# A change to a kernel

A Trainium2 kernel in raw Bass. Each change is traced through the code before it is run; then its result is given, and at the end why.

## The inputs

From the reference program:

~~~python
D_MODEL = 1024
BATCH = 1
SEQ = 512
DEPTH = 1
CHUNK = 64
Q_BLOCK = 128
EPS = 1e-6
GLA_HEADS = 4
GLA_DK = D_MODEL // 2 // GLA_HEADS
GLA_DV = D_MODEL // GLA_HEADS
GLA_GATE_RANK = 16
GLA_GATE_TEMP = 16.0
DSA_HEADS = 8
DSA_HEAD_DIM = 128
IDX_HEADS = 8
IDX_DIM = 64
TOPK_MAX = 256
N_GROUPS = 4
EXPERTS_PER_GROUP = 8
N_EXPERTS = N_GROUPS * EXPERTS_PER_GROUP
TOP_K_EXPERTS = 2
EXPERT_HIDDEN = D_MODEL // 2
GLA_QK_W = GLA_HEADS * GLA_DK
GLA_V_W = GLA_HEADS * GLA_DV
DSA_W = DSA_HEADS * DSA_HEAD_DIM
IN_SPLITS = (GLA_QK_W, GLA_QK_W, GLA_V_W, GLA_GATE_RANK, GLA_V_W,
             DSA_W, DSA_W, DSA_W, IDX_HEADS * IDX_DIM, IDX_DIM, IDX_HEADS,
             D_MODEL, D_MODEL)
IN_WIDTH = sum(IN_SPLITS)
kernel_name = "hybrid_gla_dsa_hiermoe_block"
_drawn_inputs = setup_inputs
def setup_inputs(seed: int = 0) -> dict:
    key = jax.random.key(seed)
    ks = jax.random.split(key, 24)
    f32 = jnp.float32
    L, D, F = DEPTH, D_MODEL, EXPERT_HIDDEN
    def nrm(k, shape, scale):
        return jax.random.normal(k, shape, f32) * scale
    return {
        "x": nrm(ks[0], (BATCH, SEQ, D), 1.0),
        "norm1_g": 1.0 + nrm(ks[1], (L, D), 0.05),
        "w_in": nrm(ks[2], (L, D, IN_WIDTH), D ** -0.5),
        "gla_w_a2": nrm(ks[3], (L, GLA_GATE_RANK, GLA_QK_W), GLA_GATE_RANK ** -0.5),
        "gla_b_a": nrm(ks[4], (L, GLA_QK_W), 0.02),
        "gla_norm_g": 1.0 + nrm(ks[5], (L, GLA_DV), 0.05),
        "dsa_q_norm_g": 1.0 + nrm(ks[6], (L, DSA_HEAD_DIM), 0.05),
        "dsa_k_norm_g": 1.0 + nrm(ks[7], (L, DSA_HEAD_DIM), 0.05),
        "idx_k_ln_g": 1.0 + nrm(ks[8], (L, IDX_DIM), 0.05),
        "idx_k_ln_b": nrm(ks[9], (L, IDX_DIM), 0.02),
        "w_branch_gla": nrm(ks[10], (L, GLA_V_W, D), GLA_V_W ** -0.5),
        "w_branch_dsa": nrm(ks[11], (L, DSA_W, D), DSA_W ** -0.5),
        "w_out": nrm(ks[12], (L, D, D), D ** -0.5),
        "norm2_g": 1.0 + nrm(ks[13], (L, D), 0.05),
        "w_router_group": nrm(ks[14], (L, D, N_GROUPS), D ** -0.5),
        "b_router_group": nrm(ks[15], (L, N_GROUPS), 0.01),
        "w_router_expert": nrm(ks[16], (L, D, N_EXPERTS), D ** -0.5),
        "b_router_expert": nrm(ks[17], (L, N_EXPERTS), 0.01),
        "w_exp_gate": nrm(ks[18], (L, N_EXPERTS, D, F), D ** -0.5),
        "w_exp_up": nrm(ks[19], (L, N_EXPERTS, D, F), D ** -0.5),
        "w_exp_down": nrm(ks[20], (L, N_EXPERTS, F, D), F ** -0.5),
    }
def setup_inputs(seed=0):
    import zlib
    import numpy as np
    out = dict(_drawn_inputs(seed))
    spreads = {}
    factors = {'gla_b_a': 5.175,
     'dsa_q_norm_g': 3.841,
     'dsa_k_norm_g': 3.947,
     'idx_k_ln_b': 3.817,
     'b_router_group': 31.508,
     'b_router_expert': 5.509}
    for name, (base, spread) in spreads.items():
        noise = np.random.default_rng([zlib.crc32(name.encode()), seed]).standard_normal(out[name].shape)
        drawn = base * np.exp(spread * noise) if base else spread * noise
        out[name] = __import__('jax').numpy.asarray(drawn.astype(out[name].dtype))
    for name, factor in factors.items():
        out[name] = (out[name] * factor).astype(out[name].dtype)
    return out
~~~

## The kernel

This version passes the check below. Parts that the changes do not touch are left out, as marked.

~~~python
from contextlib import ExitStack
import numpy as np
import concourse.bass as bass
from concourse import mybir
ALU = mybir.AluOpType
ACT = mybir.ActivationFunctionType
F32 = mybir.dt.float32
F32R = mybir.dt.float32r
BF16 = mybir.dt.bfloat16
I32 = mybir.dt.int32
U32 = mybir.dt.uint32
AX = mybir.AxisListType.X
P = 128
CHUNK = 64
# ... lines 15 to 19 left out
WIDE = 64
NEG = -1.0e30
TAKEN = -3.0e38
PIECE = 4096
class Steps:
# ... lines 25 to 30 left out
    def settle(self, n=None):
        self.eng.wait_ge(self.sem, self.base + (self.n if n is None else n))
def encoder_block(nc, x, norm1_g, w_in, gla_w_a2, gla_b_a, gla_norm_g, dsa_q_norm_g, dsa_k_norm_g,
# ... lines 34 to 36 left out
    _, S, D = x.shape
# ... lines 38 to 43 left out
    ID = idx_k_ln_g.shape[1]
    G = w_router_group.shape[2]
    NE = w_router_expert.shape[2]
    EPG = NE // G
    F = w_exp_gate.shape[3]
    IH = (w_in.shape[2] - (2 * GH * DK + 2 * D + RANK + 3 * D + ID + 2 * D)) // (ID + 1)
    TOPK = min(TOPK_MAX, S // 4)
    T = S // P
    K = D // P
    NCH = S // CHUNK
    BLK = 512
    HALF = F // 2
# ... lines 56 to 63 left out
    PAIRS_E = NE // 2
    MAX_TILES = (S - 1) // SLOTS + 1
    xd = x[0].rearrange("(t p) d -> p t d", p=P)
    outd = out[0].rearrange("(t p) d -> p t d", p=P)
# ... lines 68 to 71 left out
    x2_rows = nc.dram_tensor("x2_rows", (S, D), F32).ap()
# ... lines 73 to 76 left out
    wdd = w_exp_down[0].rearrange("e (h p c) d -> e p h c d", h=2, c=2)
    with ExitStack() as ctx:
# ... lines 79 to 100 left out
        bank = [ctx.enter_context(nc.psum_tensor(f"bank{i}", [P, 512], F32)) for i in range(8)]
        def piece(i, n=1, words=None, off=0):
            return arena[:, i * PIECE + off:i * PIECE + off + (words or n * PIECE - off)]
        def piece_r(i, words=PIECE, off=0):
# ... lines 105 to 128 left out
        x2 = piece(10).rearrange("p (t d) -> p t d", t=T)
# ... lines 130 to 160 left out
        R = len(ring)
# ... lines 162 to 164 left out
        def wdn_half(e, h):
            return second_halves[e] if h == 1 and e < 2 else wdn[e % 3][:, h]
        def both_of(e):
            i, j = ring[2 * e % R], ring[(2 * e + 1) % R]
            a, b = min(i, j), max(i, j)
            both = arena[:, a * PIECE:(b + 1) * PIECE].rearrange("p (q w) -> p q w", w=PIECE)[:, ::(b - a), :]
            return both.rearrange("p q (k f) -> p q k f", k=K), int(i > j)
        def product_bank(e):
            return bank[{1: 6, NE - 1: 4}.get(e, 0)]
        def y_bank(e):
            return bank[{1: 3, NE - 1: 7}.get(e, 1)]
        def gate_half(e):
            return product_bank(e)[:, both_of(e)[1] * HALF:(both_of(e)[1] + 1) * HALF]
        def up_half(e):
            return product_bank(e)[:, (1 - both_of(e)[1]) * HALF:(2 - both_of(e)[1]) * HALF]
# ... lines 180 to 182 left out
        y_hi = [[piece_r(i, 512, at + 512 * hf) for hf in range(2)] for i, at in y_places]
        y_lo = [[piece_r(i, 512, at + 1024 + 512 * hf) for hf in range(2)] for i, at in y_places]
        pick = [piece_r(11, 512, at) for at in (3584, 1024)]
        m_pick = [piece_r(0, 512, 512 * hf) for hf in range(2)]
        m_scratch = piece(0, words=D, off=1024)
        rsg = m2(1024, 2 * TOP_E * T * NE).rearrange("p (k t v e) -> p k t v e", k=TOP_E, t=T, v=2)
        ident = sb("ident", [P, P])
        before = sb("before", [P, P], BF16)
# ... lines 191 to 193 left out
        eps = sb("eps", [P, 1])
        no_token = sb("no_token", [P, MORE, 2], I32)
        bias = [bias0, sb("bias1", [P, 2 * P]), bias2, sb("bias3", [P, 4 * P])]
        in_slot = bias[3][:, :].rearrange("p (t k r) -> p t k r", t=T, k=TOP_E)
# ... lines 198 to 204 stand in the diff
        lngb = sb("lngb", [ID, 2])
        wi = sb("wi", [P, T, IH])
        ms = sb("ms", [P, T])
        rs = sb("rs", [P, T])
# ... lines 209 to 224 left out
        slot_no = sb("slot_no", [P, WIDE])
# ... lines 226 to 246 left out
        idx_pair = sb("idx_pair", [P, PAIRS_E], I32)
        tok_pair = sb("tok_pair", [P, 2, PAIRS_E])
        row_more = sb("row_more", [P, 2], I32)
        tok_more = sb("tok_more", [P, 2])
        names = """setup_done g1_loaded wsm_loaded small_loaded ms_ready xn_ready xT_ready hT_hi_ready hT_lo_ready
# ... lines 252 to 254 left out
            qk_rms_ready qk_ready bias_ready a_ready a_abs a_exp la_ready suf_ready kd_ready kdec_ready
            ind_ready decay_ready kv_ready state_ready o_ready o_normed oT_ready AT_ready logit_ready
            lmax_ready prob_ready probn_ready pT_ready pT_evicted av_done BT_ready AT_used f_free f_ready mix_ready
            x_again low_mix_used x_out_ready x2_ready h2_ms x2_stored x2T_ps x2T_ready lg_ps lg_taken exps_in exps_out
            maskb_ready rank_ready counts_ready placed idx_ps idx_ready rsg_ready sel_ready last_sel_ready slot_sc_ps slot_sc_ready scattered_more table_zero
            small_w_ready own_ready xg_T he_ready gu_ready silu_ready hid_ready hidT_ps hidT_ready
            gu_part y_ready y_hi_ready y_lo_ready pick_ready comb_ps x_added
            m_w m_idx m_xg m_pick m_comb m_added
            wr_loaded rs_ready
            ki_std_ready ors_ready h2_rs gla_loaded m_sq m_root m_rs out_stored dve_s act_s pool_s""".split()
        s = {n: sem(n) for n in names}
        wout_lo_ready = [sem(f"wout_lo_ready{i}") for i in range(2)]
        acc_free = [sem(f"acc_free{i}") for i in range(2)]
        x_loaded = [sem(f"x_loaded{i}") for i in range(T)]
        w_loaded = [sem(f"w_loaded{i}") for i in range(8)]
        wgu_loaded = [sem(f"wgu_loaded{i}") for i in range(R)]
        wdn_loaded = [sem(f"wdn_loaded{i}") for i in range(3)]
# ... lines 272 to 274 left out
        N_IQ, N_GQ, N_GK, N_GV, N_GR, N_Q, N_DV, N_SA, N_END = [
# ... lines 276 to 278 left out
        def pair_places(pair):
            b, second = divmod(pair, 2)
            if b in (B_GK, B_GV + 1, B_GR + 1):
                return 2 * 3 + second, 2 * 4 + second
            if b == B_DV:
                return 2 * 10 + 1 - second, 2 * 8 + 1 - second
            if pair == 2 * B_SA:
                return 2 * 5 + 1, 2 * 8
            return 2 * 1 + second, 2 * 2 + second
# ... lines 288 to 305 left out
        split_behind = list(loads_behind)
# ... lines 307 to 309 left out
        ADMITTED = slice(P, S)
        def split_through(n):
            upto = n
            while upto < min(n + 4, Q_END - 1) and split_behind[upto + 1] <= n:
                upto += 1
            return upto
        SETUP_EPS, SETUP_WSM, SETUP_IDENT, SETUP_ALL, SETUP_TOKENS = 1, 2, 3, 4, 5
# ... lines 317 to 326 stand in the diff
        def wdn_loads(e):
            return 16 * (e // 3 + 3)
        def combined_in(e):
# ... lines 330 to 339 stand in the diff
        UNITS = H * T
        SMALL_DMAS = 9
        def first_rows_T(k):
            return bank[2 + k % 6][:, k // 6 * P:(k // 6 + 1) * P]
# ... lines 344 to 352 left out
        def _(sp):
# ... lines 354 to 359 left out
            with nc.allow_non_contiguous_dma(reason="a few narrow columns, once"):
# ... lines 361 to 402 left out
            for hf in range(2):
                sp.dma_start(wout_sb[hf], woutd[:, :, hf * BLK:(hf + 1) * BLK]).then_inc(s["wout_loaded"], 16)
# ... lines 405 to 409 left out
            def load_down(e):
                sp.dma_start(wdn[e % 3], wdd[e]).then_inc(wdn_loaded[e % 3], 16)
            def load_down_half(e, h, c=slice(0, 2)):
                sp.dma_start(wdn_half(e, h)[:, c, :], wdd[e][:, h, c, :]).then_inc(wdn_loaded[e % 3], 16)
# ... lines 414 to 421 left out
            sp.dma_start(x2, xd).then_inc(s["x_again"], 16)
            CHUNKS = slice(0, K), slice(0, K // 2), slice(K // 2, K)
            def load(u, ks=CHUNKS[0]):
# ... lines 425 to 428 left out
                sp.dma_start(w_place[u % R][:, ks, :], src[u // 2][:, ks, :]).then_inc(wgu_loaded[u % R], 16)
            def load_both(e, ks, u):
                sp.dma_start(w_place[2 * e % R][:, ks, :], wgd[e][:, ks, :]).then_inc(wgu_loaded[u % R], 16)
                sp.dma_start(w_place[(2 * e + 1) % R][:, ks, :], wud[e][:, ks, :]).then_inc(wgu_loaded[u % R], 16)
# ... lines 433 to 459 left out
            sp.wait_ge(s["gu_ready"], 1)
# ... lines 461 to 463 left out
            load(R + 2, CHUNKS[1])
            load(R + 3, CHUNKS[1])
            sp.wait_ge(s["gu_ready"], 2)
            load(R + 2, CHUNKS[2])
            load(R + 3, CHUNKS[2])
            for e in range(4, NE - 1):
                if e > 4:
                    sp.wait_ge(s["gu_ready"], e - 2)
# ... lines 472 to 478 left out
                if e == 4:
                    sp.wait_ge(s["y_ready"], 1)
                    load_down_half(3, 0)
                if e < NE - 2:
                    sp.wait_ge(s["y_ready"], e - 2)
                    if e == 4:
                        load_down_half(4, 0)
                    else:
                        load_down(e)
# ... lines 488 to 496 stand in the diff
                sp.wait_ge(s["y_ready"], NE)
                with sp.Fori(0, n_more) as t:
                    e = sp.value_load(own_i[0:1, bass.ds(t, 1)], min_val=0, max_val=NE - 1)
                    sp.wait_ge(s["y_ready"], t + NE)
                    sp.dma_start(w_place[0], expert(wgd, e)).then_inc(s["m_w"], 16)
# ... lines 502 to 510 stand in the diff
        @block.tensor
        def _(pe):
            mm, tr = nc.tensor.matmul, nc.tensor.transpose
# ... lines 514 to 516 left out
            def feature_pass(n, i):
# ... lines 518 to 523 left out
                cols = ADMITTED if n < N_GQ else slice(0, S)
                for k in range(K):
                    last = mm(bank[n % 2][:, cols], w[:, k, :], h[:, k, cols],
# ... lines 527 to 602 left out
            def index_logits(u):
                i, h = u // IH + 1, u % IH
                n, half = (i + 1) * P, slice(h % 2 * ID, h % 2 * ID + ID)
# ... lines 606 to 620 left out
            for n in range(N_GV, N_GR):
# ... lines 622 to 628 left out
                elif t < T:
# ... lines 630 to 635 left out
                    mm(bank[3][:, :], suffix[:, :], g_log, start=True, stop=True).then_inc(s["suf_ready"], 1)
# ... lines 637 to 644 left out
            def mean_square(j):
# ... lines 646 to 649 left out
                mm(bank[2][:, :], mean_m[:, :], sq_lo[j % 2], start=False, stop=True).then_inc(s["qk_ms_ready"], 1)
            def pair_kv(t, two):
# ... lines 652 to 658 left out
                for h in (2 * two, 2 * two + 1):
                    for c in range(2):
                        rows = slice(c * CHUNK, (c + 1) * CHUNK)
# ... lines 662 to 665 left out
            def pair_out(t):
# ... lines 667 to 669 left out
                for h in range(GH):
                    for c in range(2):
                        rows = slice(c * CHUNK, (c + 1) * CHUNK)
# ... lines 673 to 810 left out
            PASSES = (HIGH, LOW_MIX, LOW_W), (LOW_MIX, LOW_W, HIGH)
            def out_pass(n, i, ks):
                hf, t = divmod(n, T)
                m, w = ((mix_hi, wout_hi[hf]), (mix_lo, wout_hi[hf]), (mix_hi, wout_lo[hf]))[i]
                first, last_one = i == PASSES[hf][0], i == PASSES[hf][-1]
# ... lines 816 to 853 left out
            def first_rows(t, ks=range(K)):
# ... lines 855 to 858 left out
                if t == 0:
                    pe.wait_ge(s["x2_ready"], 2 * T if K - 1 in ks else T + 1)
# ... lines 861 to 876 left out
            for j in range(T):
                last = mm(bank[3][:, 0:NE], ones_b[:, :], mask_b[:, j, :],
# ... lines 879 to 884 left out
            def slot_scales():
                pe.wait_ge(s["rsg_ready"], 1)
                for t in range(T):
                    for k in range(TOP_E):
                        for half in range(2):
                            last = mm(bank[2][half * WIDE:(half + 1) * WIDE, 0:2 * NE], in_slot[:, t, k, :],
# ... lines 891 to 893 left out
            def gather_transposes(b, done, ks=range(K)):
                for k in ks:
                    last = tr(bank[4 + k // 4 * 3][:, k % 4 * P:(k % 4 + 1) * P],
# ... lines 897 to 918 stand in the diff
                                  halves[k // 2][:, k % 2, hf * 512:(hf + 1) * 512], start=(k == 0), stop=(k == F // P - 1))
                last.then_inc(done, 1)
            def combine_tile(onto, picked, hi, lo, t, done):
                mm(onto, picked[:, t * P:(t + 1) * P], hi, start=True, stop=False)
                mm(onto, picked[:, t * P:(t + 1) * P], lo, start=False, stop=True).then_inc(done, 1)
            def combine(tiles):
                for c in tiles:
                    p, j = divmod(c, TILES)
                    hf, t = divmod(j, T)
                    if t == 0:
                        pe.wait_ge(s["pick_ready"], 2 * p + hf + 1)
                        pe.wait_ge(s["y_lo_ready"], 4 * p + 4 if hf else 4 * p + 3)
# ... lines 931 to 963 stand in the diff
                gather_transposes(p % 2, s["xg_T"], ks)
            def transposes_of(e):
                pe.wait_ge(s["hid_ready"], e + 1)
                hidden_transposes(s["hidT_ps"])
            def down_of(e):
                pe.wait_ge(s["hidT_ready"], e + 1)
# ... lines 970 to 976 stand in the diff
            for e in range(2):
# ... lines 978 to 1000 stand in the diff
                    pe.wait_ge(s["m_w"], t * 48 + 48)
                    pe.wait_ge(s["he_ready"], t + (NE + 1))
                    gate_up(bank[0], both_of(0)[0], 0, s["gu_ready"])
                    pe.wait_ge(s["hid_ready"], t + (NE + 1))
                    hidden_transposes(s["hidT_ps"])
                    pe.wait_ge(s["hidT_ready"], t + (NE + 1))
                    down(bank[1], [wdn[0][:, h] for h in range(2)], 0, s["y_ready"])
                    pe.wait_ge(s["y_lo_ready"], t * 2 + (2 * NE + 2))
                    pe.wait_ge(s["m_pick"], t * 2 + 2)
                    for j in range(TILES):
                        hf, i = divmod(j, T)
                        if j >= 3:
# ... lines 1013 to 1019 stand in the diff
            act.wait_ge(s["setup_done"], SETUP_EPS)
            A(orr[:, 0:1], eps[:, 0:1], ACT.Sqrt)
            def square_rows(i, t):
# ... lines 1023 to 1025 left out
            def root_rows(i, t):
                act.wait_ge(s["ms_ready"], i + 1)
                A(ms[:, t:t + 1], ms[:, t:t + 1], ACT.Sqrt, bias=eps[:, 0:1]).then_inc(s["rs_ready"], 1)
            for i, t in enumerate((*LATER, 0)):
                square_rows(i, t)
                root_rows(i, t)
            done = [1]
            def split_hi(upto):
                while done[0] <= min(upto, Q_END - 1):
                    q = done[0]
# ... lines 1036 to 1038 left out
                    A(quarter(w_hi, q), quarter(w_raw, q), ACT.Copy).then_inc(s["whi_ready"], 1)
                    done[0] += 1
# ... lines 1041 to 1050 left out
            A(wsm_hi, wsm, ACT.Copy).then_inc(s["wsm_hi_ready"], 1)
# ... lines 1052 to 1059 left out
            for c in range(4):
# ... lines 1061 to 1063 left out
                A(qiT[:, c, ADMITTED], bank[n % 2][:, ADMITTED], ACT.Copy).then_inc(acc_free[n % 2], 1)
# ... lines 1065 to 1067 left out
                if c == 3:
                    act.wait_ge(s["ki_norm_step"], KI_VAR)
                    A(ki_raw[0:ID, :], bank[6][0:ID, :], ACT.Sqrt, bias=eps[0:ID, 0:1]).then_inc(s["ki_std_ready"], 1)
            def evict_tokens(n, first, dst, func=ACT.Copy):
                half, t = divmod(n - first, T)
                act.wait_ge(s["acc_ready"], n + 1)
                A(dst[:, t, half * BLK:(half + 1) * BLK], bank[n % 2][:, :], func).then_inc(acc_free[n % 2], 1)
# ... lines 1075 to 1088 left out
            def gate_log(t):
                act.wait_ge(s["a_abs"], t + 1)
                A(g_log, g_abs, ACT.Exp).then_inc(s["act_s"], 1)
                act.wait_ge(s["act_s"], t + 1)
                A(g_abs, g_log, ACT.Ln, bias=one[:, 0:1]).then_inc(s["a_exp"], 1)
# ... lines 1094 to 1110 left out
            def root(j):
# ... lines 1112 to 1114 left out
                A(rms[j % 2], bank[2][:, :], ACT.Sqrt, bias=eps[:, 0:1]).then_inc(s["qk_rms_ready"], 1)
            def evict_out(t, hf):
                act.wait_ge(s["oT_ready"], 2 * t + hf + 1)
                A(AT[:, 4 * hf:4 * hf + 4, t * P:(t + 1) * P],
                  bank[7][:, :].rearrange("p (k t) -> p k t", k=4), ACT.Copy).then_inc(s["AT_ready"], 1)
            for j in range(2 * H):
# ... lines 1121 to 1127 left out
                A(sq_hi[j % 2], sq[j % 2], ACT.Copy).then_inc(s["qk_sq_ready"], 1)
# ... lines 1129 to 1133 left out
                if r == 2:
# ... lines 1135 to 1138 left out
                    last.then_inc(s["act_s"], 1)
                    act.wait_ge(s["act_s"], T + t + 1)
                    A(ors[:, t, :], oms[:, t, :], ACT.Sqrt, bias=eps[:, 0:1]).then_inc(s["ors_ready"], 1)
# ... lines 1142 to 1155 left out
            def hi_of(dst, src, k, done_):
                A(dst[:, k], src[:, k], ACT.Copy).then_inc(s[done_], 1)
# ... lines 1158 to 1163 left out
            def evict_probT(u):
# ... lines 1165 to 1168 left out
                A(probT[u % 2][:, 0:n], bank[4 + u % 2][:, 0:n], ACT.Copy).then_inc(s["pT_evicted"], 1)
            def evict_head(h):
                act.wait_ge(s["av_done"], T * (h + 1))
                A(BT[:, h, :], bank[6 + h % 2][:, :], ACT.Copy).then_inc(s["BT_ready"], 1)
# ... lines 1173 to 1203 left out
            rows = x2_rows.rearrange("(t p) d -> p t d", p=P)
# ... lines 1205 to 1210 left out
            def root_of_x2(t):
                act.wait_ge(s["h2_ms"], T + t + 2)
                A(ms[:, t:t + 1], ms[:, t:t + 1], ACT.Sqrt, bias=ms_first[:, t:t + 1]).then_inc(s["h2_rs"], 1)
            def evict_x2T(t, hf):
                act.wait_ge(s["x2T_ps"], T * hf + t + 1)
                A(x2T[:, 4 * hf:4 * hf + 4, t * P:(t + 1) * P],
                  bank[hf][:, :].rearrange("p (k t) -> p k t", k=4), ACT.Copy).then_inc(s["x2T_ready"], 1)
# ... lines 1218 to 1220 left out
            A(ms_first[:, :], ms_first[:, :], ACT.Identity, bias=eps[:, 0:1]).then_inc(s["h2_ms"], 1)
            act.dma_start(rows[:, :, 0:BLK], x2[:, :, 0:BLK]).then_inc(s["x2_stored"], 16)
            for t in range(T):
                evict_x2T(t, 0)
            for t in range(T):
                act.wait_ge(s["x2_ready"], T + t + 1)
                evict_x2T(t, 1)
                act.dma_start(rows[:, t, BLK:D], x2[:, t, BLK:D]).then_inc(s["x2_stored"], 16)
# ... lines 1229 to 1233 left out
            def high_parts(onto, b, q, done):
                for hf in range(2):
                    half = (hf + q) % 2
                    rows = slice(half * WIDE, (half + 1) * WIDE)
                    A(y_hi[b][hf][rows, :], onto[rows, :], ACT.Copy).then_inc(done, 1)
            act.wait_ge(s["slot_sc_ready"], 1)
# ... lines 1240 to 1258 stand in the diff
                with act.Fori(0, n_more) as t:
                    act.wait_ge(s["m_xg"], t * 16 + 16)
                    A(m_scratch[0:WIDE, :], xg[0][0:WIDE, :], ACT.Square, scale=float(D) ** -0.5,
                      accum_out=m_ms[0:WIDE, :]).then_inc(s["m_sq"], 1)
                    act.wait_ge(s["m_sq"], t + 1)
                    A(m_ms[0:WIDE, :], m_ms[0:WIDE, :], ACT.Sqrt, bias=eps[0:WIDE, 0:1]).then_inc(s["m_root"], 1)
                    act.wait_ge(s["gu_ready"], t + (NE + 1))
                    act.wait_ge(s["m_rs"], t * 3 + 3)
                    A(silu_g, gate_half(0), ACT.Silu, scale=m_sc[:, 0:1]).then_inc(s["silu_ready"], 1)
                    act.wait_ge(s["hidT_ps"], t + (NE + 1))
                    A(hidT, bank[5][:, 0:HALF].rearrange("p (c h s) -> p c h s", c=2, h=2), ACT.Copy)\
# ... lines 1270 to 1283 stand in the diff
            st = Steps(dve, s["dve_s"])
            st.did(V.memset(gate_in[0:GATE_LO, :].bitcast(F32), 1.0))
            st.did(V.memset(gate_in[GATE_LO:GATE_HI_AGAIN, :].bitcast(F32), 0.0))
            st.did(V.memset(gate_in[GATE_HI_AGAIN:GATE_ROWS, :].bitcast(F32), 1.0))
# ... lines 1288 to 1292 left out
            def lo_of_rows(n, k, cols, picture):
                dve.wait_ge(s["hT_hi_ready"], n + k + 1)
                V.scalar_tensor_tensor(hT_lo[:, k, cols], picture, g1c[:, k:k + 1],
                                       hT_hi[:, k, cols].bitcast(F32), ALU.mult, ALU.subtract)\
                    .then_inc(s["hT_lo_ready"], 1)
            for i, t in enumerate(LATER):
# ... lines 1299 to 1304 left out
            V.tensor_tensor(wsm_lo, wsm, wsm_hi.bitcast(F32), ALU.subtract).then_inc(s["wsm_lo_ready"], 1)
# ... lines 1306 to 1335 left out
            for i in range(1, T):
                n = (i + 1) * P
                for h in range(IH):
# ... lines 1339 to 1342 left out
                    else:
                        dve.wait_ge(s["relu_used"], u)
                        V.scalar_tensor_tensor(bias[i][:, :], relu[u % 2][:, 0:n], wi[:, i, h:h + 1],
                                               bias[i][:, :], ALU.mult, ALU.add).then_inc(s["relu_used"], 1)
# ... lines 1347 to 1371 left out
            for t in range(T):
                dve.wait_ge(s["a_exp"], t + 1)
                st.settle()
                V.tensor_tensor(g_log, g_min, g_abs, ALU.subtract).then_inc(s["la_ready"], 1)
# ... lines 1376 to 1411 left out
            for n in range(N_GR, N_Q):
                half, t = divmod(n - N_GR, T)
# ... lines 1414 to 1477 left out
            V.engine_nop().then_inc(s["f_free"], 1)
# ... lines 1479 to 1494 left out
            for k in range(K):
                dve.wait_ge(s["wout_hi_ready"], k + 1)
                V.tensor_tensor(wout_lo[0][:, k, :], wout_sb[0][:, k, :], wout_hi[0][:, k, :].bitcast(F32),
                                ALU.subtract).then_inc(wout_lo_ready[0], 1)
            dve.wait_ge(s["x_again"], 16)
            def add(n):
                hf, t = divmod(n, T)
                dve.wait_ge(s["x_out_ready"], n + 1)
                V.tensor_tensor(x2[:, t, hf * BLK:(hf + 1) * BLK], bank[4 + n % 4][:, :],
                                x2[:, t, hf * BLK:(hf + 1) * BLK], ALU.add).then_inc(s["x2_ready"], 1)
# ... lines 1505 to 1559 left out
            def evict_gathered(q, done, g2=g2w):
# ... lines 1561 to 1565 left out
                last.then_inc(done, 1)
# ... lines 1567 to 1583 left out
            V.engine_nop().then_inc(s["exps_in"], 1)
# ... lines 1585 to 1656 left out
            def add_tile(j, picture):
                hf, t = divmod(j, T)
                return V.tensor_tensor(x2[:, t, hf * BLK:(hf + 1) * BLK], picture,
                                       x2[:, t, hf * BLK:(hf + 1) * BLK], ALU.add)
            def add_combined(tiles):
                for c in tiles:
                    dve.wait_ge(s["comb_ps"], c + 1)
                    if c >= TILES:
                        dve.wait_ge(s["x_added"], c - TILES + 1)
                    add_tile(c % TILES, bank[COMB_BANKS[c % 3]][:, :]).then_inc(s["x_added"], 1)
            def pick_tokens(p):
# ... lines 1668 to 1673 stand in the diff
                V.tensor_tensor(y_lo[b][hf][rows, :], onto[rows, :], y_hi[b][hf][rows, :].bitcast(F32), ALU.subtract)\
                    .then_inc(done, 1)
            def gated(e):
                dve.wait_ge(s["silu_ready"], e + 1)
                if e in (1, NE - 1):
                    dve.wait_ge(s["hidT_ps"], e)
                V.scalar_tensor_tensor(hid, up_half(e), slot_sc[:, 1, e:e + 1], silu_g,
                                       ALU.mult, ALU.mult).then_inc(s["hid_ready"], 1)
            def low_parts(e):
                for hf in range(2):
                    dve.wait_ge(s["y_hi_ready"], 2 * e + hf + 1)
                    low_part(y_bank(e), e // 2 % 2, e % 2, hf, s["y_lo_ready"])
            gated(0)
            gated(1)
            low_parts(0)
            dve.wait_ge(s["xg_T"], 2)
            for q in range(2):
                evict_gathered(q, s["he_ready"])
            low_parts(1)
            pick_tokens(0)
            for e in range(2, NE - 2):
                p, q = divmod(e, 2)
                gated(e)
                if p + 1 < PAIRS_E:
                    dve.wait_ge(s["xg_T"], p + 2)
                    evict_gathered(q, s["he_ready"])
                first, second, third = combined_in(e)
                add_combined(first + second + third)
# ... lines 1702 to 1720 stand in the diff
                    V.tensor_copy(tok_more[0:WIDE, 0:1], row_more[0:WIDE, 0:1])
                    V.tensor_copy(tok_more[WIDE:P, 1:2], row_more[WIDE:P, 0:1]).then_inc(s["m_rs"], 1)
                    dve.wait_ge(s["m_root"], t + 1)
                    V.reciprocal(m_sc[0:WIDE, 0:1], m_ms[0:WIDE, :])
                    V.reciprocal(m_sc[WIDE:P, 0:1], m_ms[0:WIDE, :]).then_inc(s["m_rs"], 1)
# ... lines 1726 to 1728 left out
                    for hf in range(2):
                        V.tensor_scalar(m_pick[hf], tok_iota, tok_more[:, hf:hf + 1], None, ALU.is_equal)\
                            .then_inc(s["m_pick"], 1)
# ... lines 1732 to 1735 left out
                    for hf in range(2):
                        dve.wait_ge(s["y_hi_ready"], t * 2 + (2 * NE + hf + 1))
                        low_part(bank[1], 0, 0, hf, s["y_lo_ready"])
                    for j in range(TILES):
# ... lines 1740 to 1749 stand in the diff
            st = Steps(pool, s["pool_s"])
            def step(instruction):
                st.did(instruction)
                st.settle()
# ... lines 1754 to 1761 left out
            ones_where(ident[:, :], 1.0, (0, 1, [[-1, P]]), (0, -1, [[1, P]]))
            pool.engine_nop().then_inc(s["setup_done"], 1)
# ... lines 1764 to 1779 left out
            def split_lo(first, end):
                for q in range(first, end):
                    pool.wait_ge(s["whi_ready"], q + 1)
                    Q.tensor_tensor(quarter(w_lo, q), quarter(w_raw, q), quarter(w_hi, q).bitcast(F32),
                                    ALU.subtract).then_inc(s["wlo_ready"], 1)
# ... lines 1785 to 1801 left out
            pool.engine_nop().then_inc(s["setup_done"], 1)
# ... lines 1803 to 1858 left out
            for k in range(K):
                pool.wait_ge(s["wout_hi_ready"], K + k + 1)
                Q.tensor_tensor(wout_lo[1][:, k, :], wout_sb[1][:, k, :], wout_hi[1][:, k, :].bitcast(F32),
                                ALU.subtract).then_inc(wout_lo_ready[1], 1)
            pool.wait_ge(s["table_zero"], 16)
            def scatter(entries, k, t, end, done):
                pool.indirect_dma_start(
                    out=row_token, out_offset=bass.IndirectOffsetOnAxis(ap=entries[:, k, t:t + 1], axis=0),
                    in_=entry[:, k, t, :], in_offset=None, bounds_check=end - 1, oob_is_err=False)\
                    .then_inc(done, 16)
# ... lines 1869 to 1880 left out
            def gather(sl, tokens, done):
                pool.indirect_dma_start(
                    out=xg[sl], out_offset=None, in_=x2_rows,
                    in_offset=bass.IndirectOffsetOnAxis(ap=tokens, axis=0),
                    bounds_check=S - 1, oob_is_err=False).then_inc(done, 16)
# ... lines 1886 to 1894 left out
            with pool.If(n_more > 0):
                pool.wait_ge(s["xg_T"], PAIRS_E)
# ... lines 1897 to 1901 left out
                for t in range(MORE):
                    with pool.If(n_more > t):
                        if t >= 1:
                            pool.wait_ge(s["xg_T"], PAIRS_E + t)
                            pool.wait_ge(s["m_sq"], t)
                            pool.wait_ge(s["m_rs"], 3 * t)
                        for half in range(2):
                            pool.dma_start(row_more[half * WIDE:half * WIDE + SLOTS, :],
                                           row_token[t * SLOTS:(t + 1) * SLOTS, :]).then_inc(s["m_idx"], 16)
                        pool.wait_ge(s["m_idx"], 32 * (t + 1))
# ... lines 1912 to 1930 left out
~~~

## The check

Each version is built for the chip and then run in the instruction-level simulator with its race detector on. The run must end, and the outputs must be finite and agree with the reference within bounds. A version can fail by a data race, a semaphore race, a deadlock, NaN or inf, wrong values, a read of memory that it has not written, or a refusal by the build. The simulator fills memory that was never written with NaN and refuses most reads of bytes that still belong to an earlier tile.

## Change 1, to the kernel above

~~~diff
--- before.py
+++ after.py
@@ -198,7 +198,10 @@
         tok_of = m2(2560, T * TOP_E * NE).rearrange("p (t k q e) -> p t k q e", t=T, k=TOP_E, q=2)
         silu_g = bias[1][:, :]
         hid = bias[3][:, 0:256]
-        hidT = bias[3][:, 256:512].rearrange("p (c h s) -> p c h s", c=2, h=2)
+        hidT, hidT_last = [columns.rearrange("p (c h s) -> p c h s", c=2, h=2)
+                           for columns in (bias[3][:, 256:512], piece(5, words=256))]
+        def hidT_of(e):
+            return hidT_last if e == NE - 1 else hidT
         tok_iota = sb("tok_iota", [P, S])[:, :]
         g1c = sb("g1c", [P, K])
         gqk = sb("gqk", [P, 2])
@@ -317,10 +320,18 @@
         KI_MEAN, KI_CEN, KI_SQ, KI_VAR = 1, 2, 3, 4
         TILES = 2 * T
         COMB_BANKS = (2, 3, 6)
-        COPIED = {3: 0, TILES - 1: 4}
+        COPIED = {1: 0, 3: 2, 5: 3}
+        LAST_BANKS = 6, 0, 1, 2, 4, 3, 5, 7
         ADDED = [j for j in range(TILES) if j not in COPIED]
         def last_added(j):
             return TILES * (PAIRS_E - 1) + ADDED.index(j) + 1
+        def last_copied(j):
+            return 2 * T + list(COPIED).index(j) + 1
+        ALL_ADDED, ALL_COPIED = last_added(ADDED[-1]), 2 * T + len(COPIED)
+        y_last = y_hi[(PAIRS_E - 1) % 2], y_lo[(PAIRS_E - 1) % 2]
+        def rows_of(e, hf):
+            half = (hf + e) % 2
+            return slice(half * WIDE, (half + 1) * WIDE), slice((1 - half) * WIDE, (2 - half) * WIDE)
         LOTS = {R: 4, R + 1: 4, R + 2: 2, R + 3: 2, 2 * NE - 4: 2, 2 * NE - 3: 2, 2 * NE - 2: 2, 2 * NE - 1: 2}
         def wgu_loads(u):
             return 16 * sum(LOTS.get(v, 1) for v in range(u % R, u + 1, R))
@@ -330,10 +341,7 @@
             p, q = divmod(e, 2)
             if p == 0:
                 return [], [], []
-            tiles = list(range(TILES * (p - 1), TILES * p))
-            if p == PAIRS_E - 1:
-                return ([], tiles[6:], []) if q else (tiles[:3], tiles[3:4], tiles[4:6])
-            tiles = tiles[T * q:T * q + T]
+            tiles = list(range(TILES * (p - 1), TILES * p))[T * q:T * q + T]
             first = 2 if q else 0
             return tiles[:first], tiles[first:first + 1], tiles[first + 1:]
         assert NE % 3 == 2 and NE % 2 == 0
@@ -488,9 +496,11 @@
             sp.wait_ge(s["gu_ready"], NE - 3)
             load_both(NE - 1, CHUNKS[1], 2 * NE - 2)
             load_both(NE - 1, CHUNKS[2], 2 * NE - 1)
-            for e in (NE - 2, NE - 1):
-                sp.wait_ge(s["y_ready"], e - 2)
-                load_down(e)
+            sp.wait_ge(s["y_ready"], NE - 4)
+            load_down(NE - 2)
+            sp.wait_ge(s["y_ready"], NE - 3)
+            for h in range(2):
+                load_down_half(NE - 1, h)
             sp.wait_ge(s["own_ready"], 1)
             n_more = sp.value_load(own_i[0:1, MORE:MORE + 1], min_val=0, max_val=MORE)
             with sp.If(n_more > 0):
@@ -502,9 +512,13 @@
                     sp.dma_start(w_place[1], expert(wud, e)).then_inc(s["m_w"], 16)
                     sp.dma_start(wdn[0], expert_down(e))\
                         .then_inc(s["m_w"], 16)
-            for j in ADDED:
+                    sp.wait_ge(s["m_added"], t * TILES + TILES)
+            for j in (1, 0, 3, 2, 5, 4, 6, 7):
                 hf, t = divmod(j, T)
-                sp.wait_ge(s["x_added"], last_added(j))
+                if j in COPIED:
+                    sp.wait_ge(s["act_s"], last_copied(j))
+                else:
+                    sp.wait_ge(s["x_added"], last_added(j))
                 sp.dma_start(outd[:, t, hf * BLK:(hf + 1) * BLK], x2[:, t, hf * BLK:(hf + 1) * BLK])\
                     .then_inc(s["out_stored"], 16)
             sp.wait_ge(s["out_stored"], 16 * TILES)
@@ -897,22 +911,23 @@
                               xg[b].rearrange("p (q k) -> p k q", k=K)[:, k, :], ident[:, :])
                 if K - 1 in ks:
                     last.then_inc(done, 1)
-            def gate_up(onto, both, q, done, parts=(), second_lot=None):
-                for k in range(K):
+            def gate_up(onto, both, q, done, parts=(), ks=range(K)):
+                for k in ks:
                     if k in parts:
                         last.then_inc(s["gu_part"], 1)
-                    if k == K // 2 and second_lot is not None:
-                        pe.wait_ge(*second_lot)
                     for hf in range(2):
                         last = mm(onto[hf * WIDE:(hf + 1) * WIDE, :], hTe[q][:, k, :],
                                   both[:, :, k, hf * HALF:(hf + 1) * HALF], start=(k == 0), stop=(k == K - 1))
-                last.then_inc(done, 1)
+                if K - 1 in ks:
+                    last.then_inc(done, 1)
             def hidden_transposes(done):
                 for c in range(2):
                     last = tr(bank[5][:, c * P:(c + 1) * P], hid.rearrange("p (q c) -> p c q", c=2)[:, c, :], ident[:, :])
                 last.then_inc(done, 1)
-            def down(onto, halves, q, done):
+            def down(onto, halves, q, done, hidT=hidT, second_lot=None):
                 for k in range(F // P):
+                    if k == F // P // 2 and second_lot is not None:
+                        pe.wait_ge(*second_lot)
                     for hf in range(2):
                         half = (hf + q) % 2
                         last = mm(onto[half * WIDE:(half + 1) * WIDE, :], hidT[:, k % 2, k // 2, :],
@@ -931,33 +946,47 @@
                     if c >= 3:
                         pe.wait_ge(s["x_added"], c - 2)
                     combine_tile(bank[COMB_BANKS[c % 3]][:, :], pick[hf], y_hi[p % 2][hf], y_lo[p % 2][hf], t, s["comb_ps"])
+            def keep(j):
+                hf, t = divmod(j, T)
+                mm(bank[LAST_BANKS[j]][:, :], ident[:, :], x2[:, t, hf * BLK:(hf + 1) * BLK], start=True, stop=False)
+            def last_part(j, q):
+                hf, t = divmod(j, T)
+                return mm(bank[LAST_BANKS[j]][:, :], pick[q][:, t * P:(t + 1) * P], y_last[q][hf],
+                          start=(q == 0 and j not in COPIED), stop=(q == 1))
             def combine_last():
-                p = PAIRS_E - 1
-                pe.wait_ge(s["x_added"], TILES * p)
-                for j, b in COPIED.items():
-                    hf, t = divmod(j, T)
-                    mm(bank[b][:, :], ident[:, :], x2[:, t, hf * BLK:(hf + 1) * BLK], start=True, stop=False)
-                for j in range(TILES):
-                    hf, t = divmod(j, T)
-                    if t == 0:
-                        pe.wait_ge(s["pick_ready"], 2 * p + hf + 1)
-                        pe.wait_ge(s["y_lo_ready"], 4 * p + 4 if hf else 4 * p + 3)
-                    b = COPIED[j] if j in COPIED else COMB_BANKS[ADDED.index(j) % 3]
-                    if j not in COPIED and ADDED.index(j) >= 3:
-                        pe.wait_ge(s["x_added"], last_added(ADDED[ADDED.index(j) - 3]))
-                    cols = slice(t * P, (t + 1) * P)
-                    mm(bank[b][:, :], pick[hf][:, cols], y_hi[p % 2][hf], start=j not in COPIED, stop=False)
-                    mm(bank[b][:, :], pick[hf][:, cols], y_lo[p % 2][hf], start=False, stop=True)\
-                        .then_inc(s["comb_ps"], 1)
+                both = 2 * (NE - 2)
+                pe.wait_ge(s["pick_ready"], 2 * PAIRS_E)
+                pe.wait_ge(s["y_lo_ready"], both + 1)
+                for j in range(2):
+                    last_part(j, 0)
+                pe.wait_ge(s["y_lo_ready"], both + 2)
+                for j in range(2, T):
+                    last_part(j, 0)
+                keep(5)
+                last_part(4, 0)
+                pe.wait_ge(s["y_lo_ready"], both + 3)
+                for j in range(T):
+                    last_part(j, 1).then_inc(s["comb_ps"], 1)
+                for j in (5, 6):
+                    last_part(j, 0)
+                pe.wait_ge(s["y_lo_ready"], both + 4)
+                for j in (4, 5, 6):
+                    last_part(j, 1).then_inc(s["comb_ps"], 1)
+                last_part(7, 0)
+                last_part(7, 1).then_inc(s["comb_ps"], 1)
             def product(e):
                 gate, up = 2 * e, 2 * e + 1
-                up_loaded = wgu_loaded[up % R], wgu_loads(up)
                 pe.wait_ge(wgu_loaded[gate % R], wgu_loads(gate))
-                if e < NE - 2:
-                    pe.wait_ge(*up_loaded)
+                pe.wait_ge(wgu_loaded[up % R], wgu_loads(up))
                 pe.wait_ge(s["he_ready"], e + 1)
-                gate_up(product_bank(e), both_of(e)[0], e % 2, s["gu_ready"], {0: (2, 4, 6), 1: (4,)}.get(e, ()),
-                        up_loaded if e >= NE - 2 else None)
+                gate_up(product_bank(e), both_of(e)[0], e % 2, s["gu_ready"], {0: (2, 4, 6), 1: (4,)}.get(e, ()))
+            def product_front(e):
+                pe.wait_ge(wgu_loaded[2 * e % R], wgu_loads(2 * e))
+                pe.wait_ge(s["he_ready"], e + 1)
+                gate_up(product_bank(e), both_of(e)[0], e % 2, s["gu_ready"], ks=range(K // 2))
+            def product_back(e):
+                pe.wait_ge(wgu_loaded[(2 * e + 1) % R], wgu_loads(2 * e + 1))
+                gate_up(product_bank(e), both_of(e)[0], e % 2, s["gu_ready"], ks=range(K // 2, K))
             def next_rows(p, ks=range(K)):
                 pe.wait_ge(s["he_ready"], 2 * p)
                 pe.wait_ge(xg_loaded[p % 2], 16 * ((p + 1) // 2))
@@ -970,7 +999,8 @@
                 pe.wait_ge(wdn_loaded[e % 3], wdn_loads(e))
                 if e >= 1 and y_bank(e) is bank[1]:
                     pe.wait_ge(s["y_lo_ready"], 2 * e)
-                down(y_bank(e), [wdn_half(e, h) for h in range(2)], e % 2, s["y_ready"])
+                down(y_bank(e), [wdn_half(e, h) for h in range(2)], e % 2, s["y_ready"], hidT_of(e),
+                     (wdn_loaded[e % 3], wdn_loads(e) + 16) if e == NE - 1 else None)
             product(0)
             slot_scales()
             product(1)
@@ -978,23 +1008,37 @@
                 transposes_of(e)
                 next_rows(1, range(e * K // 2, (e + 1) * K // 2))
                 down_of(e)
-            for e in range(2, NE):
+            for e in range(2, NE - 2):
                 first, second, third = combined_in(e)
-                if e < NE - 1:
-                    product(e)
-                if e % 2 == 0 and e < NE - 2:
+                product(e)
+                if e % 2 == 0:
                     next_rows(e // 2 + 1)
                 combine(first)
-                if e == NE - 2:
-                    product(NE - 1)
                 transposes_of(e)
                 combine(second)
                 down_of(e)
                 combine(third)
+            before_last = range(TILES * (PAIRS_E - 2), TILES * (PAIRS_E - 1))
+            product_front(NE - 2)
+            combine(before_last[0:3])
+            product_back(NE - 2)
+            combine(before_last[3:6])
+            transposes_of(NE - 2)
+            product_front(NE - 1)
+            combine(before_last[6:8])
+            product_back(NE - 1)
+            pe.wait_ge(s["x_added"], TILES * (PAIRS_E - 1))
+            keep(1)
+            pe.wait_ge(s["hidT_ready"], NE - 1)
+            transposes_of(NE - 1)
+            keep(3)
+            down_of(NE - 2)
+            down_of(NE - 1)
+            combine_last()
             n_more = pe.value_load(own_i[0:1, MORE:MORE + 1], min_val=0, max_val=MORE)
             with pe.If(n_more > 0):
-                pe.wait_ge(s["x_added"], TILES * (PAIRS_E - 1))
-                pe.wait_ge(s["y_lo_ready"], 2 * NE)
+                pe.wait_ge(s["x_added"], ALL_ADDED)
+                pe.wait_ge(s["act_s"], ALL_COPIED)
                 with pe.Fori(0, n_more) as t:
                     pe.wait_ge(s["m_xg"], t * 16 + 16)
                     gather_transposes(0, s["xg_T"])
@@ -1013,7 +1057,6 @@
                             pe.wait_ge(s["m_added"], t * TILES + (j - 2))
                         combine_tile(bank[COMB_BANKS[j % 3]][:, :], m_pick[hf], y_hi[0][hf], y_lo[0][hf], i, s["m_comb"])
                     pe.wait_ge(s["m_added"], t * TILES + TILES)
-            combine_last()
         @block.scalar
         def _(act):
             A = nc.scalar.activation
@@ -1240,19 +1283,34 @@
             def silu(e):
                 act.wait_ge(s["gu_ready"], e + 1)
                 A(silu_g, gate_half(e), ACT.Silu, scale=slot_sc[:, 0, e:e + 1]).then_inc(s["silu_ready"], 1)
-            for e in range(NE):
+            def evict_hidT(e):
+                act.wait_ge(s["hidT_ps"], e + 1)
+                A(hidT_of(e), bank[5][:, 0:HALF].rearrange("p (c h s) -> p c h s", c=2, h=2), ACT.Copy)\
+                    .then_inc(s["hidT_ready"], 1)
+            for e in range(NE - 2):
                 p, q = divmod(e, 2)
-                if e not in (1, NE - 1):
+                if e != 1:
                     silu(e)
-                act.wait_ge(s["hidT_ps"], e + 1)
-                A(hidT, bank[5][:, 0:HALF].rearrange("p (c h s) -> p c h s", c=2, h=2), ACT.Copy)\
-                    .then_inc(s["hidT_ready"], 1)
-                if e in (0, NE - 2):
+                evict_hidT(e)
+                if e == 0:
                     silu(e + 1)
                 act.wait_ge(s["y_ready"], e + 1)
                 if p >= 2:
                     act.wait_ge(s["comb_ps"], TILES * (p - 1))
                 high_parts(y_bank(e), p % 2, q, s["y_hi_ready"])
+            for e in (NE - 2, NE - 1):
+                silu(e)
+                evict_hidT(e)
+            act.wait_ge(s["comb_ps"], TILES * (PAIRS_E - 2))
+            for e in (NE - 2, NE - 1):
+                act.wait_ge(s["y_ready"], e + 1)
+                for hf in range(2):
+                    rows, _ = rows_of(e, hf)
+                    A(y_last[e % 2][hf][rows, :], y_bank(e)[rows, :], ACT.Copy).then_inc(s["y_hi_ready"], 1)
+            for j in COPIED:
+                hf, t = divmod(j, T)
+                act.wait_ge(s["comb_ps"], TILES * (PAIRS_E - 1) + j + 1)
+                A(x2[:, t, hf * BLK:(hf + 1) * BLK], bank[LAST_BANKS[j]][:, :], ACT.Copy).then_inc(s["act_s"], 1)
             n_more = act.value_load(own_i[0:1, MORE:MORE + 1], min_val=0, max_val=MORE)
             with act.If(n_more > 0):
                 act.wait_ge(s["comb_ps"], TILES * (PAIRS_E - 1))
@@ -1270,14 +1328,6 @@
                         .then_inc(s["hidT_ready"], 1)
                     act.wait_ge(s["y_ready"], t + (NE + 1))
                     high_parts(bank[1], 0, 0, s["y_hi_ready"])
-            for i, (j, b) in enumerate(COPIED.items()):
-                hf, t = divmod(j, T)
-                act.wait_ge(s["comb_ps"], TILES * (PAIRS_E - 1) + j + 1)
-                A(x2[:, t, hf * BLK:(hf + 1) * BLK], bank[b][:, :], ACT.Copy).then_inc(s["act_s"], 1)
-                act.wait_ge(s["act_s"], 2 * T + i + 1)
-                act.dma_start(outd[:, t, hf * BLK:(hf + 1) * BLK], x2[:, t, hf * BLK:(hf + 1) * BLK])\
-                    .then_inc(s["out_stored"], 16)
-            act.wait_ge(s["out_stored"], 16 * TILES)
         @block.vector
         def _(dve):
             V = nc.vector
@@ -1668,6 +1718,13 @@
                 for hf in range(2):
                     V.tensor_scalar(pick[hf], tok_iota, tok_pair[:, hf, p:p + 1], None, ALU.is_equal)\
                         .then_inc(s["pick_ready"], 1)
+            def pick_last():
+                for q in range(2):
+                    for hf in range(2):
+                        rows, _ = rows_of(q, hf)
+                        last = V.tensor_scalar(pick[q][rows, :], tok_iota[rows, :], tok_pair[rows, hf, PAIRS_E - 1:PAIRS_E],
+                                               None, ALU.is_equal)
+                    last.then_inc(s["pick_ready"], 1)
             def low_part(onto, b, q, hf, done):
                 half = (hf + q) % 2
                 rows = slice(half * WIDE, (half + 1) * WIDE)
@@ -1702,19 +1759,25 @@
                 if q == 1:
                     pick_tokens(p)
                 low_parts(e)
-            first, second, third = combined_in(NE - 2)
+            before_last = range(TILES * (PAIRS_E - 2), TILES * (PAIRS_E - 1))
+            add_combined(before_last[0:3])
             gated(NE - 2)
-            add_combined(first)
+            add_combined(before_last[3:8])
+            pick_last()
             gated(NE - 1)
-            add_combined(second + third)
-            low_parts(NE - 2)
-            first, second, third = combined_in(NE - 1)
-            add_combined(first + second + third)
-            pick_tokens(PAIRS_E - 1)
-            low_parts(NE - 1)
+            for e in (NE - 2, NE - 1):
+                for hf in range(2):
+                    rows, other = rows_of(e, hf)
+                    dve.wait_ge(s["y_hi_ready"], 2 * e + hf + 1)
+                    V.tensor_tensor(y_last[e % 2][hf][other, :], y_bank(e)[rows, :],
+                                    y_last[e % 2][hf][rows, :].bitcast(F32), ALU.subtract).then_inc(s["y_lo_ready"], 1)
+            for j in ADDED:
+                dve.wait_ge(s["comb_ps"], TILES * (PAIRS_E - 1) + j + 1)
+                add_tile(j, bank[LAST_BANKS[j]][:, :]).then_inc(s["x_added"], 1)
             n_more = dve.value_load(own_i[0:1, MORE:MORE + 1], min_val=0, max_val=MORE)
             with dve.If(n_more > 0):
-                dve.wait_ge(s["x_added"], TILES * (PAIRS_E - 1))
+                dve.wait_ge(s["x_added"], ALL_ADDED)
+                dve.wait_ge(s["act_s"], ALL_COPIED)
                 with dve.Fori(0, n_more) as t:
                     dve.wait_ge(s["xg_T"], t + (PAIRS_E + 1))
                     evict_gathered(0, s["he_ready"])
@@ -1740,10 +1803,6 @@
                         dve.wait_ge(s["m_comb"], t * TILES + (j + 1))
                         add_tile(j, bank[COMB_BANKS[j % 3]][:, :]).then_inc(s["m_added"], 1)
                     dve.wait_ge(s["m_added"], t * TILES + TILES)
-            for j in ADDED:
-                dve.wait_ge(s["comb_ps"], TILES * (PAIRS_E - 1) + j + 1)
-                dve.wait_ge(s["x_added"], TILES * (PAIRS_E - 1))
-                add_tile(j, bank[COMB_BANKS[ADDED.index(j) % 3]][:, :]).then_inc(s["x_added"], 1)
         @block.gpsimd
         def _(pool):
             Q = nc.gpsimd
~~~

### Trace

1. Inventory, in diff order.
 - `hidT_last` is `piece(5, words=256)`, used for expert 31 through `hidT_of`.
 - `COPIED`, `LAST_BANKS`, `last_copied`, `y_last` and `rows_of` are new names over banks 0-7, x2, y_hi[1] and y_lo[1].
 - `combined_in` loses its case for the last pair.
 - SP splits the down weights of expert 31 into two DMAs, waits on m_added in the loop, and stores all eight output tiles.
 - PE: `gate_up` takes `ks`, `down` takes `hidT` and `second_lot`, and `keep`, `last_part`, `combine_last` and the tail order are new.
 - ACT: the tail of experts 30 and 31 and the three copies change, and the output DMAs go.
 - DVE: `pick_last`, cross-half low parts and the final adds change; the `n_more` branch waits differently.

2. Numbers. T=4, TILES=8, NE=32, PAIRS_E=16. ADDED = [0,2,4,6,7], so `last_added` gives 121..125. `last_copied` gives 9, 10, 11 for tiles 1, 3, 5, on top of the 2*T=8 act_s counts that the removed code also assumed.

3. Does the tail of products and combines deadlock? PE runs front(30) and combine 112-114, needing y_lo_ready 59 and pick_ready 29. DVE gave both at expert 29. DVE adds 112-114, then `gated(30)`. PE runs back(30), then 115-117; 117 waits x_added 115, which follows `gated(30)`, which needs silu 30, which needs gu_ready 31 from back(30). That is already issued. Next come transposes(30), front(31), 118, 119, back(31). `gated(31)` needs hidT_ps 31, already issued. No cycle.

4. Are the banks free for the last eight tiles? `keep(1)` opens bank 0, which held product 30; PE passed hid_ready 31 in `transposes_of(30)`, and `gated(30)` follows silu 30. `keep(3)` and `keep(5)` open banks 2 and 3, last used by combines 117 and 118, and x_added 120 is waited for. Tile 0 uses bank 6 (combine 119), covered too. Tile 2 uses bank 1, y of expert 30; it is written only after `pe.wait_ge(s["y_lo_ready"], both + 2)`, when both halves have been read. Tile 4 uses bank 4, product 31, behind hid_ready 32. Tile 6 uses bank 5, behind hidT_ready 32. Tile 7 uses bank 7 after y_lo_ready 64. Each open group has its own bank, so no `first_mm` clears another group's bits.

5. Is the arithmetic right? `y_last[0]` is y_hi[1] and `y_last[1]` is y_lo[1]. For expert 31, hf 0: half=1, so hi goes to rows 64-127 and lo to rows 0-63. `pick_last` gives `pick[1]` rows 64-127 from `tok_pair[rows, 0, 15]` and rows 0-63 from hf 1. In the old layout those are the places of expert q=1's tokens. So pick[q] names one expert's tokens on both halves, and one matmul adds hi plus lo. Tiles 1, 3 and 5 get x2 through `keep`, the rest through `add_tile`. Values agree.

6. Overwrites of pick and y. `pick_last` follows the add of 119, behind comb_ps 120, so pair 14's reads are over. ACT writes y_hi[1] and y_lo[1] after `act.wait_ge(s["comb_ps"], TILES * (PAIRS_E - 2))` = 112, when pair 13 has been read. The DVE low part has one PSUM and one SBUF input, both on `rows`, with the output on `other`; `V.reciprocal(m_sc[WIDE:P, 0:1], m_ms[0:WIDE, :])` moves across halves the same way. With one SBUF input, the two-quadrant hang does not apply.

7. Is a wait lost in the final adds? The old `dve.wait_ge(s["x_added"], TILES * (PAIRS_E - 1))` is gone, but comb_ps 121 and later come from PE after its own wait for x_added 120. That orders both the DVE adds and the ACT copies over x2.

8. hidT_last. `evict_hidT(31)` follows hidT_ps 32, hence every gate and up matmul, and down(30) still reads the other hidT. Who else owns piece 5 stands in lines left out (ring, y_places); no conflict is visible in print.

9. Split gate_up: front(30) waits on the semaphore of u=60, back on that of u=61. `load_both` posts its two first-half DMAs to u=60 and the two second-half ones to u=61. Each wait asks for the full total on its own semaphore, so a mixture cannot satisfy it.

10. Does the split down weight keep that property? SP issues, with nothing between:
 `for h in range(2): load_down_half(NE - 1, h)`
 Each ends in `.then_inc(wdn_loaded[e % 3], 16)`, so both go to wdn_loaded[1]. `wdn_loads(28)` = 16*12 = 192 and `wdn_loads(31)` = 16*13 = 208; after both halves the total is 224. PE waits first `pe.wait_ge(wdn_loaded[e % 3], wdn_loads(e))` = 208, runs k=0 and 1 on half 0, then waits 224 at k=2.

11. Can 208 be reached without half 0 having landed? Both DMAs are in flight together from 192. The Trainium skill's DMA page says a DMA adds to its semaphore in parts as its engines finish, that completion is not FIFO per issuing engine, and that two DMAs in flight sharing one semaphore can fill an intermediate count from the later one. Eight counts from each half make 208 with half 0 incomplete. Nothing on SP lies between the two: the only gate is `sp.wait_ge(s["y_ready"], NE - 3)`, before both. Nothing on PE closes it either, since `second_lot` guards half 1 only.

12. Was that exposure already there? The old `load_down(31)` was one DMA and 208 its full count. In the loop, `load_down(e)` waits y_ready e-2, so expert e-3's down has already consumed the slot's previous load; one load is outstanding. The new wait at 208 is an intermediate count of two unordered increments, and half 0 is read on it.

13. Remaining places. SP's output waits cover every tile, and out_stored totals 16*8 from eight DMAs. Inside `n_more`, the m_added wait orders the extra adds before the stores. PE and DVE wait ALL_ADDED=125 and ALL_COPIED=11 before reusing the banks and x2.

14. Weighing. Values, banks, deadlock and operand legality close. The fault found is the wait for 208 on wdn_loaded[1], which either half's increments can help meet; it exists on every run as a structure, and a race detector should report the semaphore ahead of any data symptom. The remaining doubts are whether the simulator takes same-queue DMAs as ordered, and the unseen owner of piece 5. The forecast is a semaphore race.

Verdict before the run: it fails with a semaphore race (chance of passing: 24 in 100).

### Result

The version failed with a semaphore race.

~~~text
SemaphoreRace: PE (I-5546) waits for semaphore $249 wdn_loaded1 >= 208, which can be met by SP (I-440) (incremented it to 208) and also by SP (I-441) (incremented it to 224): on hardware the wait may pass after either.
~~~

## Trying a fix

Steps 10 and 11 found this fault: I-440 and I-441 are the two `load_down_half(NE - 1, h)` DMAs, raising `wdn_loaded1` from 192 to 208 and 224 with no order between them, while `down_of(31)` waits for 208. Half 0 must complete before half 1 is issued; the count of 208 then has one meaning, and no new semaphore is needed.

~~~diff
--- before.py
+++ after.py
@@ -500,6 +500,7 @@
             load_down(NE - 2)
             sp.wait_ge(s["y_ready"], NE - 3)
-            for h in range(2):
-                load_down_half(NE - 1, h)
+            load_down_half(NE - 1, 0)
+            sp.wait_ge(wdn_loaded[(NE - 1) % 3], wdn_loads(NE - 1))
+            load_down_half(NE - 1, 1)
             sp.wait_ge(s["own_ready"], 1)
             n_more = sp.value_load(own_i[0:1, MORE:MORE + 1], min_val=0, max_val=MORE)
~~~

SP passes 208 only when half 0 has added its full 16 to the 192 already consumed by expert 28, so half 1 is ordered after every increment that PE's wait counts. PE still starts on half 0 and waits for 224 at k=2. SP waits only for its own DMA, so no cycle arises. The remaining risk is a fault hidden behind this one, such as the unseen owner of piece 5 or an unordered access in the new tail. Chance of passing: 80 in 100.

The patched version passed the check.

The run confirms that the semaphore race is gone and that no other fault showed in the check; the patched version was not run on a chip. The patch cures the fault: 208 now means that half 0 has landed. PE may still start on it before half 1 arrives. Given up is the overlap of the two half loads with each other, and SP's later work also waits for half 0. The try's "Half 0 must complete before half 1 is issued" is one way and not the only one: a semaphore of its own for half 1, waited for at k=2, would also keep its increments out of the wait for 208.

## Why change 1 failed

For a wait for at least a count, an increment it did not count, but that can help meet it in place of one it counted, is safe only when ordered after the wait or after the increments it counted. The Trainium skill's DMA page gives the ground: completions of DMAs in flight are not FIFO per issuing engine.

Before the change, expert 31 had one `load_down`, and PE waited for its full count.

A chip is exposed too: the page reports stale data measured on trn2 from such sharing, so PE could multiply weights that have not landed. This kernel itself was not run on a chip.

The trace in hindsight. Steps 10 to 12 decided it.

Step 3 is false in "117 waits x_added 115, which follows `gated(30)`". Count 115 comes from the add of 114, in `add_combined(before_last[0:3])`, ahead of `gated(30)`. The first combine whose wait follows it is 118, waiting for 116. The order still closes without a cycle.

Step 9 rested on left-out lines: the printed `load_both` calls are for expert 31, with u=62 and u=63; those for expert 30 at u=60 and u=61 are not printed. Step 8 left the owner of piece 5 open; the patched version, which keeps `hidT_last` there, passed the check. Step 1 is false in calling `COPIED` and `combine_last` new: both stood in the kernel before, and the change only rewrites them.

The result settles step 14's doubt for the semaphore: the checker does not take the increments of two DMAs issued one after the other by SP as ordered.

To carry over. Where two DMAs share a semaphore and a consumer waits for a count that only the first is meant to supply, check that the second's increments are ordered after that wait or after the increments it counts. Otherwise give the second a semaphore of its own. Splitting one load into two DMAs, so that the consumer can start on the first part, is one way to arrive there.
